# A change to a kernel

A Trainium2 kernel in Tile for eight cores. Each change is traced through the code before it is run; then its result is given, and at the end why.

## The inputs

From the reference program:

~~~python
D_MODEL = 2048
BATCH = 1
SEQ = 256
DEPTH = 2
N_MEM = 256
GRID_W = 64
HEAD_DIM = 128
MIX_WIDTH = D_MODEL
MEM_HEADS = 4
MEM_WIDTH = MEM_HEADS * HEAD_DIM
TOK_WIDTH = MIX_WIDTH - MEM_WIDTH
CHUNK = 128
A_GROUPS = TOK_WIDTH // HEAD_DIM
A_GROUP_DIM = HEAD_DIM
Q_HEADS = TOK_WIDTH // HEAD_DIM
KV_HEADS = 4
Q_PER_KV = Q_HEADS // KV_HEADS
KV_WIDTH = KV_HEADS * HEAD_DIM
Q_BLOCK = 128
ROPE_THETA = 10000.0
ROPE_PAIRS = HEAD_DIM // 4
D_FF = ((8 * D_MODEL // 3 + 255) // 256) * 256
N_MIXERS = 2
N_A = (DEPTH + 1) // 2
N_B = DEPTH // 2
EPS = 1e-6
kernel_name = "hybrid_gmlp_axial_gqa_memory_encoder"
_drawn_inputs = setup_float32
def setup_float32(seed: int = 0) -> dict:
    key = jax.random.key(0)
    ks = jax.random.split(key, 20)
    f32 = jnp.float32
    def nrm(k, shape, fan_in):
        return jax.random.normal(k, shape, f32) * (fan_in ** -0.5)
    def gain(k, shape):
        return 1.0 + 0.02 * jax.random.normal(k, shape, f32)
    return {
        "x": jax.random.normal(ks[0], (BATCH, SEQ, D_MODEL), f32),
        "mem": jax.random.normal(ks[1], (BATCH, N_MEM, D_MODEL), f32),
        "g_mix": gain(ks[2], (DEPTH, D_MODEL)),
        "g_ffn": gain(ks[3], (DEPTH, D_MODEL)),
        "w_in_a": nrm(ks[4], (N_A, D_MODEL, 2 * TOK_WIDTH + MEM_WIDTH), D_MODEL),
        "g_v_a": gain(ks[5], (N_A, TOK_WIDTH)),
        "w_spatial": nrm(ks[6], (N_A, A_GROUPS, CHUNK, CHUNK), CHUNK),
        "b_spatial": 0.02 * jax.random.normal(ks[7], (N_A, A_GROUPS, CHUNK), f32),
        "w_in_b": nrm(ks[8], (N_B, D_MODEL, TOK_WIDTH + 2 * KV_WIDTH + MEM_WIDTH), D_MODEL),
        "g_q_b": gain(ks[9], (N_B, HEAD_DIM)),
        "g_k_b": gain(ks[10], (N_B, HEAD_DIM)),
        "g_mem": gain(ks[11], (DEPTH, D_MODEL)),
        "w_mem_kv": nrm(ks[12], (DEPTH, D_MODEL, 2 * MEM_WIDTH), D_MODEL),
        "g_mq": gain(ks[13], (DEPTH, HEAD_DIM)),
        "g_mk": gain(ks[14], (DEPTH, HEAD_DIM)),
        "w_out": nrm(ks[15], (DEPTH, MIX_WIDTH, D_MODEL), MIX_WIDTH),
        "w_gate_up": nrm(ks[16], (DEPTH, D_MODEL, 2 * D_FF), D_MODEL),
        "w_down": nrm(ks[17], (DEPTH, D_FF, D_MODEL), D_FF),
    }
def setup_float32(seed=0):
    import zlib
    import numpy as np
    out = dict(_drawn_inputs(seed))
    spreads = {}
    factors = {'g_mix': 3.162,
     'g_ffn': 3.025,
     'g_v_a': 4.681,
     'b_spatial': 4.845,
     'g_q_b': 8.0,
     'g_k_b': 8.0,
     'g_mem': 8.0,
     'g_mq': 8.0,
     'g_mk': 8.0}
    for name, (base, spread) in spreads.items():
        noise = np.random.default_rng([zlib.crc32(name.encode()), seed]).standard_normal(out[name].shape)
        drawn = base * np.exp(spread * noise) if base else spread * noise
        out[name] = __import__('jax').numpy.asarray(drawn.astype(out[name].dtype))
    for name, factor in factors.items():
        out[name] = (out[name] * factor).astype(out[name].dtype)
    return out
def setup_inputs():
    return {k: jnp.asarray(v).astype(jnp.bfloat16) for k, v in setup_float32(0).items()}
~~~

## The kernel

This version passes the check below. Parts that the changes do not touch are left out, as marked.

~~~python
import numpy as np
import concourse.bass as bass
from concourse import mybir
from concourse.masks import make_identity
AX = ("core_a", "core_b", "hbm")
GROUPS = [list(range(8))]
BF = mybir.dt.bfloat16
F32 = mybir.dt.float32
H = mybir.dt.float16
AF = mybir.ActivationFunctionType
ALU = mybir.AluOpType
EPS = 1e-6
PACE_US = 2.4
DEP = mybir.DependencyInfo(mybir.DependencyClass.Sync, mybir.DependencyReason.DATA)
D = 2048
# ... lines 16 to 18 left out
FT = ((0, 128), (128, 128), (256, 128), (384, 112), (496, 112), (608, 96))
# ... lines 20 to 38 left out
def kernel(tc, ins, outs):
    nc = tc.nc
    out = outs[0]
    ve, se, te, gp = nc.vector, nc.scalar, nc.tensor, nc.gpsimd
    pid = nc.sync.partition_id()
    j = nc.sync.snap(pid // 2)
    par = nc.sync.snap(pid % 2)
    vpid = nc.vector.partition_id()
    vj = nc.vector.snap(vpid // 2)
    vpar = nc.vector.snap(vpid % 2)
    vp64 = nc.vector.snap(vpar * 64)
    vp128 = nc.vector.snap(vpar * 128)
    vp256 = nc.vector.snap(vpar * 256)
    vq256 = nc.vector.snap(256 - vp256)
# ... lines 53 to 59 left out
    ):
        def mm(name="mm"):
            return mmp.tile([128, 512], F32, name=name, tag="mm")
        def tr(cols=512, dt=H):
            return trp.tile([128, cols], dt, name="tr", tag="tr")
# ... lines 65 to 68 left out
        def wload(out, in_, us=None):
            d = nc.sync.dma_start(out=out, in_=in_)
            if us is None:
                us = 2.0 / 333e3
                for v in out.shape:
                    us *= v
                if 2 * out.shape[-1] < 512:
                    us *= 2
            start = paced[-1][1] if paced else 0.0
            for (_, e, prev) in reversed(paced):
                if e <= start - PACE_US:
                    tc.add_manual_dep(d.ins, prev.ins.name, DEP, reason="pace")
                    break
            while held:
                tc.add_manual_dep(d.ins, held.pop().ins.name, DEP, reason="hold")
            paced.append((start, start + us, d))
            return d
# ... lines 86 to 105 left out
        wa = kview(ins["w_in_a"][0])
        w_in_a = wp.tile([128, 16, 640], BF, name="w_in_a", tag="w_in", bufs=1)
        def load_in_a(k0, k1):
            for (o, n, off) in ((0, 256, pid * 192), (256, 256, pid * 192 + 1536), (512, 128, j * 128 + 3072)):
                d = wload(w_in_a[:, k0:k1, o:o + n], wa[:, k0:k1, bass.ds(off, n)])
# ... lines 111 to 118 stand in the diff
        def load_kv(l):
            t = wp.tile([128, 2, 1024], BF, name=f"w_kv{l}", tag="w_kv", bufs=1)
            for i in range(2):
                wload(t[:, i, :], ins["w_mem_kv"][l][128 * i:128 * i + 128, :])
            return t
        w_kv = [load_kv(0), None]
        def load_wout(l):
            t = wp.tile([128, 16, 256], BF, name=f"w_out{l}", tag="w_out", bufs=1)
            v = t[:].rearrange("p (r s) c -> p r s c", s=2)
            w = ins["w_out"][l]
            if l == 0:
                tok = w[0:1536, :].rearrange("(r s) c -> s r c", s=192)
# ... lines 131 to 144 stand in the diff
            o, n = CH[ci]
            t = gu[l].get((ci, kh, gi)) or wp.tile([128, 8, 384], BF, name=f"gu{l}_{ci}{gi}{kh}", tag="gu", bufs=7)
            for k in ks:
                wload(t[:, k:k + 4, 0:n], src[:, 8 * kh + k:8 * kh + k + 4, bass.ds(pid * FL + (gi * FF + o), n)])
            gu[l][ci, kh, gi] = t
        GU = [(ci, gi, kh) for ci in range(2) for gi in range(2) for kh in range(2)]
# ... lines 151 to 161 left out
        ident_h = cp.tile([128, 128], H, name="ident_h")
        ve.tensor_copy(out=ident_h[:], in_=ident[:])
        ident_f = cp.tile([128, 128], F32, name="ident_f")
        ve.tensor_copy(out=ident_f[:], in_=ident[:])
# ... lines 166 to 171 left out
        eps_t = cp.tile([128, 1], F32, name="eps_t")
# ... lines 173 to 175 left out
        def keep(n):
            p = mm()
            for _ in range(n):
                te.matmul(p[:], lhsT=ident[:], rhs=wk[:], start=True, stop=True)
        def power(o, s, w):
            gp.tensor_tensor(out=o, in0=s, in1=neghalf[:, 0:w], op=ALU.pow)
        def sum8(o, in_, n):
# ... lines 183 to 198 stand in the diff
                sem = cc.sems[nsem[0]]
                nsem[0] += 1
                pat = "R p f -> S p R f" if kind == "repeat" else "R p S f -> S p R f"
                inc = cc.remote_dma_broadcast_einops(dst[:], src[:], remote_sem=sem, **{kind: pat})
                cc.wait_inc(sem, inc, acquire=[dst[:]])
            def stats(ev, name, col=128):
                r = ap.tile([128, 1], F32, name=name, bufs=2)
                sum8(r[:], ev[:, :, col], D)
                power(r[:], r[:], 1)
                r2 = ap.tile([128, 1], F32, name=name + "s", bufs=2)
                ve.tensor_scalar(out=r2[:], in0=r[:], scalar1=128.0 ** -0.5, scalar2=None, op0=ALU.mult)
                return r, r2
            def xtile(ev, kt):
                R, i = divmod(kt, 2)
                return ev[:, R, 64 * i:64 * i + 64].bitcast(H)
# ... lines 214 to 216 left out
            def own_stats(own, h, pay_t):
                junk = ap.tile([128, 256], BF, name="junk", bufs=2)
# ... lines 219 to 233 left out
            for h in range(2):
                for jt in range(2):
                    last = ve.tensor_scalar(out=pays[h][1][:, 128 * jt:128 * jt + 128], in0=xp[h][:, 128 * jt:128 * jt + 128],
# ... lines 237 to 240 left out
            gate = load_in_a(4, 8)
# ... lines 242 to 250 left out
            for i in range(2):
                ve.tensor_scalar(out=mgT[:, 0, i, :], in0=mT[:, 256 * i:256 * i + 256], scalar1=gM[:, i:i + 1],
                                 scalar2=None, op0=ALU.mult)
            mss = ap.tile([128, 2], F32, name="mss")
            for h in range(2):
                junk = ap.tile([128, 256], BF, name="junk", bufs=2)
                se.activation(out=junk[:], in_=m_own[:, h, :], func=AF.Square, accum_out=mss[:, h:h + 1])
# ... lines 258 to 264 stand in the diff
                    for i in range(2):
                        te.matmul(ps[n][:], lhsT=mgT[:, l, i, 128 * h:128 * h + 128], rhs=w_kv[l][:, i, 512 * n:512 * n + 512],
# ... lines 267 to 288 stand in the diff
            gcomb = cp.tile([128, 2], F32, name="gcomb")
            p = tr(512, BF)
            te.transpose(p[:, 0:4], rows_q[:], ident[0:4, 0:4])
            te.transpose(p[:, 4:8], rows_f[:], ident[0:4, 0:4])
            gqk_m = cp.tile([128, 4], F32, name="gqk_m")
# ... lines 294 to 308 left out
            rows_v = cp.tile([1, 192], BF, name="rows_v")
            nc.sync.dma_start(out=rows_v[:], in_=ins["g_v_a"][0][bass.ds(pid * 192, 192)].rearrange("(o f) -> o f", o=1))
            ind_d = nc.inline_tensor(np.repeat(np.eye(2, dtype=np.float32), 128, axis=1), name="ind2")
            ind_f = cp.tile([2, 192], F32, name="ind_f")
            nc.sync.dma_start(out=ind_f[:], in_=ind_d[:, bass.ds(par * 64, 192)])
# ... lines 314 to 329 stand in the diff
                if jt == 0:
                    state["pay"] = payload()
                    state["sq"] = ap.tile([128, 2, 128], BF, name="sq", bufs=2)
                pay_t, pay = state["pay"]
                xs = xT[:, jt, 128 * h:128 * h + 128]
                ve.tensor_tensor(out=xs, in0=xs, in1=src, op=ALU.add)
                se.activation(out=state["sq"][:, jt, :], in_=xs, func=AF.Square)
                last = ve.tensor_scalar(out=pay[:, 128 * jt:128 * jt + 128], in0=xs,
                                        scalar1=gT[:, gcol + jt:gcol + jt + 1], scalar2=None, op0=ALU.mult)
                def fin():
                    p = tr(2, F32)
                    for i in range(2):
                        te.matmul(p[:, 0:1], lhsT=state["sq"][:, i, :], rhs=ones[:], start=(i == 0), stop=(i == 1))
                    c = se.activation(out=pay_t[:, 128:129], in_=p[:, 0:1], func=AF.Copy)
                    bcast(ev, pay_t)
                    return c
                return last, fin
            rmem = []
            def mem_take(l):
# ... lines 349 to 360 stand in the diff
                                  accum_out=ss[:, h:h + 1])
# ... lines 362 to 368 stand in the diff
                for h in range(2):
                    ve.tensor_scalar(out=kh[:, h, :], in0=p[:, 256 * h:256 * h + 128], scalar1=rmem[h][0][:],
                                     scalar2=ss[:, h:h + 1], op0=ALU.mult, op1=ALU.mult)
                return kh
            def mem_keys_t(l, kh):
                kmT = ap.tile([128, 2, 128], H, name="kmT", bufs=2)
# ... lines 375 to 380 left out
            def probs(parts, scs, n):
                sm = ap.tile([128, n], F32, name=f"sm{n}", bufs=2)
                nb = ap.tile([128, n], F32, name=f"nb{n}", bufs=2)
                prs = []
                i = 0
                for s, k in parts:
                    ve.tensor_reduce(out=nb[:, i:i + k], in_=s.rearrange("p (a b) -> p a b", a=k),
                                     axis=mybir.AxisListType.X, op=ALU.max)
# ... lines 389 to 395 stand in the diff
                        i += 1
                return prs, sm
            def norm_diag(sm, i):
                dg = ap.tile([128, 128], H, name="dg", bufs=4)
                ve.tensor_scalar(out=dg[:], in0=ident_h[:], scalar1=sm[:, i:i + 1], scalar2=None, op0=ALU.mult)
                return dg
            def out_proj(l, h, gcol, other=None, oat=12):
                state = {}
                for jt in range(2):
                    p = mm()
                    for kt in range(16):
                        R, i = divmod(kt, 2)
                        if other and (jt, kt) == (0, oat):
                            other()
                        te.matmul(p[:, 0:128], lhsT=w_out[l][:, kt, 128 * jt:128 * jt + 128],
                                  rhs=evmix[h][:, R, 128 * i:128 * i + 128], start=(kt == 0), stop=(kt == 15))
                    last = send_x(h, jt, state, gcol, evx[1][h], p[:, 0:128])
                return last
            def gate_up(l, ci, h, ev, r, between=None):
                n = CH[ci][1]
                ps = [mm(), mm()]
                for gi in range(2):
                    if gi and between:
                        between()
# ... lines 420 to 426 stand in the diff
                def send():
                    p = tr()
                    for i in range(3):
                        o, w = FT[3 * ci + i]
                        te.transpose(p[0:w, 128 * i:128 * i + 128], a[:, o - CH[ci][0]:o - CH[ci][0] + w], ident_h[:])
                    if ci == 0:
                        ve.tensor_copy(out=aT[h][0][:], in_=p[:, 0:384])
# ... lines 434 to 440 stand in the diff
                    for R in range(8):
                        yield i, R, FT[3 * ci + i][1]
            def down_x(l, h, jt, ci, p, other=None):
                for n, (i, R, kk) in enumerate(ftiles(ci)):
# ... lines 445 to 494 left out
                junk = ap.tile([128, 256], BF, name="junk", bufs=2)
# ... lines 496 to 510 left out
            junk = ap.tile([128, 128], BF, name="junkv", bufs=1)
# ... lines 512 to 520 left out
            for h in range(2):
                t = tr()
                te.transpose(t[:, 0:128], ub[h][:, 0:128], ident_h[:])
                te.transpose(t[0:64, 128:256], ub[h][:, 128:192], ident_h[:])
                tus.append(t)
            pv = mm()
            te.matmul(pv[:, 0:192], lhsT=row1[:], rhs=rows_v[:], start=True, stop=True)
            keep(6)
# ... lines 529 to 535 stand in the diff
            for h in range(2):
                t = tus[h]
                u = ap.tile([128, 256], H, name="uT", bufs=2)
# ... lines 539 to 541 left out
            mp = [ap.tile([128, 256], H, name="mp", bufs=2) for h in range(2)]
# ... lines 543 to 551 left out
            for h in range(2):
                dg = norm_diag(sm, h)
# ... lines 554 to 563 left out
            for h in range(2):
# ... lines 565 to 575 left out
                last = se.activation(out=mp[h][64:128, 128:256], in_=pm[64:128, 0:128], func=AF.Copy)
# ... lines 577 to 582 left out
            pk1 = [mem_kv(1, 0)]
            last, fin = out_proj(0, 0, 4)
            hold(last)
            load_gu(0, *GU[3], ks=(4,))
            last, fin = out_proj(0, 1, 4, fin)
            hold(last)
# ... lines 589 to 614 stand in the diff
            send()
            warm(AF.Exp)
            st = {}
            down_x(0, 0, 1, 0, pa[1])
            down_x(0, 0, 0, 1, pa[0])
            send_x(0, 0, st, 2, evx[0][0], pa[0][:, 0:128])
            down_x(0, 0, 1, 1, pa[1])
            _, fin = send_x(0, 1, st, 2, evx[0][0], pa[1][:, 0:128])
            st = {}
            for jt in range(2):
                p = mm()
                down_x(0, 1, jt, 0, p, fin if jt == 0 else None)
                down_x(0, 1, jt, 1, p)
# ... lines 628 to 634 stand in the diff
                p = mm()
# ... lines 636 to 829 stand in the diff
            wd[1] = load_wd(1)
            keep(2)
            fin()
            r3 = [stats(evx[1][h], f"rx{h}") for h in range(2)]
            xtok = ap.tile([128, 2, 256], F32, name="xtok", tag="yt")
            def mid1():
                for h in range(2):
                    p = tr(256, F32)
                    for jt in range(2):
                        te.transpose(p[:, 128 * jt:128 * jt + 128], xT[:, jt, 128 * h:128 * h + 128], ident_f[:])
# ... lines 840 to 846 stand in the diff
                evf = evx[0][h][:, :, 0:128].bitcast(BF)
                nc.sync.dma_start(out=out[0, 128 * h:128 * h + 128, :].rearrange("p (r f) -> p r f", r=8), in_=evf)
            send = ffn_up(1, evx[1], r3, mid1)
            p = mm()
# ... lines 851 to 854 left out
            ps = [mm(), mm()]
# ... lines 856 to 861 left out
~~~

## The check

Each version is built for the chip and then run in the instruction-level simulator with its race detector on. The run must end, and the outputs must be finite and agree with the reference within bounds. A version can fail by a data race, a semaphore race, a deadlock, NaN or inf, wrong values, a read of memory that it has not written, or a refusal by the build. The simulator fills memory that was never written with NaN and refuses most reads of bytes that still belong to an earlier tile. Tile gives a tile its slot at its first write; tiles of one tag take their slots in the order in which the code first writes them, while other ready work may be reordered; a deadlock over slots is found when the kernel is built.

## Change 1, to the kernel above

~~~diff
--- before.py
+++ after.py
@@ -111,8 +111,8 @@
             return d
         def load_in_b(t, n0, n1):
             wb = kview(ins["w_in_b"][0])
-            kv = ((384, 128, j * 128 + 1536), (512, 128, j * 128 + 2048))
-            qs = ((0, 256, j * 384 + par * 128), (256, 128, j * 128 + 2560))
+            kv = ((512, 128, j * 128 + 1536), (640, 128, j * 128 + 2048))
+            qs = ((0, 384, j * 384), (384, 128, j * 128 + 2560))
             pieces = [(p, k0) for part in (kv, qs) for k0 in range(0, 16, 4) for p in part]
             for (o, n, off), k0 in pieces[n0:n1]:
                 wload(t[:, k0:k0 + 4, o:o + n], wb[:, k0:k0 + 4, bass.ds(off, n)])
@@ -131,14 +131,14 @@
                 for r in (0, 4):
                     wload(v[:, r:r + 4, 0, :], tok[0:128, r:r + 4])
                 wload(v[0:64, :, 1, :], tok[128:192])
+                wload(t[64:128].rearrange("p (r s) c -> p r s c", s=2)[:, :, 1, :], w[1536:2048, :].rearrange("(r p) c -> p r c", p=64))
             else:
-                tok = w[0:1536, :].rearrange("(m s) c -> s m c", s=384)
-                vm = t[:].rearrange("p (m e s) c -> p m e s c", e=2, s=2)
-                for e in range(2):
-                    wload(vm[:, :, e, 0, :], tok[256 * e:256 * e + 128])
-                for e in range(2):
-                    wload(vm[0:64, :, e, 1, :], tok[128 + 64 * e:192 + 64 * e])
-            wload(v[64:128, :, 1, :], w[1536:2048, :].rearrange("(r p) c -> p r c", p=64))
+                v4 = t[:].rearrange("p (j g) c -> p j g c", g=4)
+                tok = w[0:1536, :].rearrange("(j g p) c -> p j g c", g=3, p=128)
+                for i in range(4):
+                    wload(v4[:, i, 0:3, :], tok[:, i])
+                wload(v4[:, :, 3, :], w[1536:2048, :].rearrange("(j p) c -> p j c", p=128))
+                return t
             return t
         def load_gu(l, ci, gi, kh, ks=(0, 4)):
             src = kview(ins["w_gate_up"][l])
@@ -183,16 +183,18 @@
             jk = ap.tile([128, 8], F32, name="jk8", bufs=2)
             ve.tensor_tensor_reduce(out=jk[:], in0=in_, in1=ones8[:], scale=1.0 / n, scalar=EPS, op0=ALU.mult, op1=ALU.add,
                                     accum_out=o)
-        evx = [[ap.tile([128, 8, 129], F32, name=f"evx{b}{h}") for h in range(2)] for b in range(2)]
-        evm = [ap.tile([128, 8, 97], F32, name=f"evm{h}") for h in range(2)]
-        eva = [[ap.tile([FT[3 * ci][1], 8, 384], H, name=f"eva{h}{ci}") for ci in range(2)] for h in range(2)]
+        evx0 = ap.tile([128, 2, 8, 129], F32, name="evx0")
+        evx = [[evx0[:, h] for h in range(2)], [ap.tile([128, 8, 129], F32, name=f"evx1{h}") for h in range(2)]]
+        evm = [ap.tile([128, 8, 128], F32, name=f"evm{h}") for h in range(2)]
+        eva = [[ap.tile([128, 8, 384], H, name=f"eva{h}{ci}") for ci in range(2)] for h in range(2)]
         evmix = [e[0][:].rearrange("p r f -> p (r f)")[:, 0:2048].rearrange("p (r f) -> p r f", r=8) for e in eva]
+        xsel = eva[0][1][:].rearrange("p r f -> p (r f)")[:, 0:2048]
         aT = [[ap.tile([FT[3 * ci][1], 384], H, name=f"aT{h}{ci}") for ci in range(2)] for h in range(2)]
         for h in range(2):
             gp.memset(aT[h][1][96:112, 256:384], 0.0)
         evrv = [ap.tile([128, 8, 1], F32, name=f"evrv{h}") for h in range(2)]
         xT = ap.tile([128, 2, 256], F32, name="xT")
-        shared = [t[:] for t in (*evx[0], *evx[1], *evm, *evrv, *eva[0], *eva[1])]
+        shared = [t[:] for t in (evx0, *evx[1], *evm, *evrv, *eva[0], *eva[1])]
         with tc.collective(replica_groups=GROUPS, shared_outs=shared, sems=29) as cc:
             nsem = [0]
             def bcast(dst, src, kind="repeat"):
@@ -258,7 +260,7 @@
             for i in range(2):
                 se.activation(out=mgT[:, 1, i, :], in_=mT[:, 256 * i:256 * i + 256], func=AF.Copy, scale=gM[:, 2 + i:3 + i])
             def mem_kv(l, h, between=None):
-                pk = ap.tile([128, 8, 97], F32, name="pk", tag="pd", bufs=2)
+                pk = ap.tile([128, 8, 128], F32, name="pk", tag="pd", bufs=2)
                 pq = pk[:].bitcast(H).rearrange("p (j q) c -> p j q c", q=2)
                 ps = [mm(), mm()]
                 for n in range(2):
@@ -267,22 +269,29 @@
                                   start=(i == 0), stop=(i == 1))
                 if between:
                     between()
-                c = gp.tensor_copy(out=pk[:, :, 96], in_=mss[:, h:h + 1].to_broadcast([128, 8]))
-                if l == 0 and h == 0:
-                    tc.add_manual_dep(c.ins, gate.ins.name, DEP, reason="the weights first")
+                if l == 0:
+                    c = gp.tensor_copy(out=pk[:, :, 96], in_=mss[:, h:h + 1].to_broadcast([128, 8]))
+                    if h == 0:
+                        tc.add_manual_dep(c.ins, gate.ins.name, DEP, reason="the weights first")
                 k4 = ps[0][:].rearrange("p (j c) -> p j c", j=4)
                 ve.tensor_copy(out=pq[:, :, 0, 0:128], in_=k4)
                 se.activation(out=pq[:, :, 1, 0:128], in_=k4, func=AF.Copy)
+                if l == 1:
+                    v4 = ps[1][:].rearrange("p (j c) -> p j c", j=4)
+                    ve.tensor_copy(out=pq[:, :, 0, 128:256], in_=v4)
+                    se.activation(out=pq[:, :, 1, 128:256], in_=v4, func=AF.Copy)
+                    return pk
                 v4 = ps[1][:].rearrange("p (j q c) -> p j q c", j=4, q=2)
                 if h == 0:
                     ve.tensor_copy(out=pq[:, :, :, 128:192], in_=v4)
                 else:
                     se.activation(out=pq[:, :, :, 128:192], in_=v4, func=AF.Copy)
                 return pk
-            def mem_send(h, pk):
-                bcast(evm[h], pk, "rearrange")
-            for h in range(2):
-                mem_send(h, mem_kv(0, h))
+            def mem_send(l, h, pk):
+                n = 128 if l else 97
+                bcast(evm[h][:, :, 0:n], pk[:, :, 0:n], "rearrange")
+            for h in range(2):
+                mem_send(0, h, mem_kv(0, h))
             for h in range(2):
                 se.activation(out=xT[:, :, 128 * h:128 * h + 128], in_=xp[h][:, 0:256].rearrange("p (a b) -> p a b", a=2),
                               func=AF.Copy)
@@ -314,16 +323,18 @@
             w_out = [load_wout(0), None]
             w_kv[1] = load_kv(1)
             rope_d = nc.inline_tensor(rope_tables(), name="rope_tab")
-            rt = ap.tile([128, 2, 2, 2, 32], F32, name="rt")
+            rt = ap.tile([128, 3, 2, 2, 32], F32, name="rt", tag="yt")
             rows_b = cp.tile([1, 2, 128], BF, name="rows_b")
             nc.sync.dma_start(out=rows_b[:, 0, :], in_=ins["g_q_b"][:, :])
             nc.sync.dma_start(out=rows_b[:, 1, :], in_=ins["g_k_b"][:, :])
             gqk = cp.tile([128, 2, 128], BF, name="gqk")
-            rtab = cp.tile([128, 2, 2, 3, 128], H, name="rtab")
+            rtab = cp.tile([128, 3, 2, 2, 128], H, name="rtab")
             gu = [{}, {}]
             for g in GU[:2]:
                 load_gu(0, *g)
-            wload(rt[:].rearrange("p h a b f -> p h a (b f)"), rope_d[:, :, :].rearrange("(h p) a d -> p h a d", p=128), 0.4)
+            rv_ = rt[:].rearrange("p h a b f -> p h a (b f)")
+            wload(rv_[:, 0:2], rope_d[:, :, :].rearrange("(h p) a d -> p h a d", p=128), 0.4)
+            wload(rv_[:, 2], rope_d[bass.ds(par * 128, 128), :, :], 0.2)
             row1 = cp.tile([1, 128], BF, name="row1")
             ve.memset(row1[:], 1.0)
             def send_x(h, jt, state, gcol, ev, src):
@@ -349,12 +360,13 @@
                 if not rmem:
                     rmem.extend(stats(evm[h], f"rmem{h}", 96) for h in range(2))
                 p = mm()
+                nc_ = 128 if l else 96
                 for h in range(2):
                     for R in range(8):
-                        te.matmul(p[:, 256 * h:256 * h + 192], lhsT=ident_h[:], rhs=evm[h][:, R, 0:96].bitcast(H),
+                        te.matmul(p[:, 256 * h:256 * h + 2 * nc_], lhsT=ident_h[:], rhs=evm[h][:, R, 0:nc_].bitcast(H),
                                   start=(R == 0), stop=(R == 7))
                 ss = ap.tile([128, 2], F32, name="kms", bufs=1)
-                vm = ap.tile([128, 2, 64], H, name="vm", bufs=2)
+                vm = ap.tile([128, 2, 2 * nc_ - 128], H, name=f"vm{l}")
                 junk = ap.tile([128, 256], BF, name="junk", bufs=2)
                 for h in range(2):
                     se.activation(out=junk[:, 0:128], in_=p[:, 256 * h:256 * h + 128], func=AF.Square, scale=rmem[h][1][:],
@@ -362,7 +374,7 @@
                 se.activation(out=ss[:], in_=ss[:], func=AF.Identity, bias=eps_t[:])
                 power(ss[:], ss[:], 2)
                 for h in range(2):
-                    se.activation(out=vm[:, h, :], in_=p[:, 256 * h + 128:256 * h + 192], func=AF.Copy, scale=rmem[h][0][:])
+                    se.activation(out=vm[:, h, :], in_=p[:, 256 * h + 128:256 * h + 2 * nc_], func=AF.Copy, scale=rmem[h][0][:])
                 return p, ss, vm
             def mem_keys(l, p, ss):
                 kh = ap.tile([128, 2, 128], H, name="kmh", bufs=1)
@@ -389,7 +401,7 @@
                     ve.scalar_tensor_tensor(out=nb[:, i:i + k], in0=nb[:, i:i + k], scalar=-1.0, in1=scs[:, i:i + k],
                                             op0=ALU.mult, op1=ALU.mult)
                     for q in range(k):
-                        pr = ap.tile([128, 256], H, name="pr", bufs=6)
+                        pr = ap.tile([128, 256], H, name="pr", bufs=4)
                         se.activation(out=pr[:], in_=s[:, 256 * q:256 * q + 256], func=AF.Exp, scale=scs[:, i:i + 1],
                                       bias=nb[:, i:i + 1], accum_out=sm[:, i:i + 1])
                         prs.append(pr)
@@ -420,7 +432,7 @@
                     for kt in range(16):
                         te.matmul(ps[gi][:, 0:n], lhsT=xtile(ev, kt), rhs=gu[l][ci, kt // 8, gi][:, kt % 8, 0:n],
                                   start=(kt == 0), stop=(kt == 15))
-                s = ap.tile([128, 384], H, name="s", bufs=2)
+                s = ap.tile([128, 384], H, name="s", tag="pd", bufs=2)
                 a = ap.tile([128, 384], H, name="a", bufs=2)
                 se.activation(out=s[:, 0:n], in_=ps[0][:, 0:n], func=AF.Silu, scale=r[0][:])
                 ve.scalar_tensor_tensor(out=a[:, 0:n], in0=ps[1][:, 0:n], scalar=r[0][:], in1=s[:, 0:n], op0=ALU.mult, op1=ALU.mult)
@@ -434,7 +446,7 @@
                     else:
                         ve.tensor_copy(out=aT[h][1][0:112, 0:256], in_=p[0:112, 0:256])
                         se.activation(out=aT[h][1][0:96, 256:384], in_=p[0:96, 256:384], func=AF.Copy)
-                    bcast(eva[h][ci], aT[h][ci])
+                    bcast(eva[h][ci][0:FT[3 * ci][1]], aT[h][ci])
                 return send
             def ftiles(ci):
                 for i in range(3):
@@ -529,7 +541,7 @@
             scq = ssq
             prs, sm = probs([(s[:], 2)], scq, 2)
             for h in range(2):
-                t = ap.tile([128, 192], F32, name="vg", bufs=2)
+                t = ap.tile([128, 192], F32, name="vg", tag="red", bufs=2)
                 ve.tensor_tensor(out=t[:], in0=vg[h][:], in1=pv[:, 0:192], op=ALU.mult)
                 vg[h] = t
             uT = []
@@ -589,26 +601,25 @@
             for g in GU[4:]:
                 load_gu(0, *g)
             wd = [load_wd(0), None]
-            w_in_b = wp.tile([128, 16, 640], BF, name="w_in_b", tag="w_in", bufs=1)
+            w_in_b = wp.tile([128, 16, 768], BF, name="w_in_b", tag="w_in", bufs=1)
             load_in_b(w_in_b, 0, 10)
             pk1.append(mem_kv(1, 1, fin))
             r1 = [stats(evx[1][h], f"rx{h}") for h in range(2)]
             for h in range(2):
-                mem_send(h, pk1[h])
+                mem_send(1, h, pk1[h])
             def mid0():
                 p = mm()
                 te.matmul(p[:, 0:256], lhsT=row1[:], rhs=rows_b[:].rearrange("o a d -> o (a d)"), start=True, stop=True)
                 ve.tensor_copy(out=gqk[:].rearrange("p a d -> p (a d)"), in_=p[:, 0:256])
-                for i in range(3):
-                    g4 = gqk[:, i // 2, :].rearrange("p (b s f) -> p b s f", b=2, s=2)
-                    for h in range(2):
-                        c4 = rtab[:, h, 0, i, :].rearrange("p (b s f) -> p b s f", b=2, s=2)
-                        s4 = rtab[:, h, 1, i, :].rearrange("p (b s f) -> p b s f", b=2, s=2)
-                        for s_ in range(2):
-                            ve.tensor_tensor(out=c4[:, :, s_, :], in0=rt[:, h, 0], in1=g4[:, :, s_, :], op=ALU.mult)
-                        ve.scalar_tensor_tensor(out=s4[:, :, 0, :], in0=rt[:, h, 1], scalar=-1.0, in1=g4[:, :, 1, :],
-                                                op0=ALU.mult, op1=ALU.mult)
-                        ve.tensor_tensor(out=s4[:, :, 1, :], in0=rt[:, h, 1], in1=g4[:, :, 0, :], op=ALU.mult)
+                for h, i in ((0, 0), (1, 0), (2, 0), (2, 1)):
+                    g4 = gqk[:, 0 if h == 2 else 1, :].rearrange("p (b s f) -> p b s f", b=2, s=2)
+                    c4 = rtab[:, h, 0, i, :].rearrange("p (b s f) -> p b s f", b=2, s=2)
+                    s4 = rtab[:, h, 1, i, :].rearrange("p (b s f) -> p b s f", b=2, s=2)
+                    for s_ in range(2):
+                        ve.tensor_tensor(out=c4[:, :, s_, :], in0=rt[:, h, 0], in1=g4[:, :, s_, :], op=ALU.mult)
+                    ve.scalar_tensor_tensor(out=s4[:, :, 0, :], in0=rt[:, h, 1], scalar=-1.0, in1=g4[:, :, 1, :],
+                                            op0=ALU.mult, op1=ALU.mult)
+                    ve.tensor_tensor(out=s4[:, :, 1, :], in0=rt[:, h, 1], in1=g4[:, :, 0, :], op=ALU.mult)
             send = ffn_up(0, evx[1], r1, mid0)
             pa = [mm(), mm()]
             down_x(0, 0, 0, 0, pa[0])
@@ -628,7 +639,6 @@
                 last, finB = send_x(1, jt, st, 2, evx[0][1], p[:, 0:128])
             hold(last)
             load_in_b(w_in_b, 10, 16)
-            rx2 = [stats(evx[0][0], "rx0")]
             kT = ap.tile([128, 2, 128], H, name="kT")
             vt = ap.tile([128, 2, 128], H, name="vt")
             def z_kv(h, others={}):
@@ -636,194 +646,191 @@
                 for kt in range(16):
                     if kt in others:
                         others[kt]()
-                    te.matmul(p[:, 0:256], lhsT=xtile(evx[0][h], kt), rhs=w_in_b[:, kt, 384:640], start=(kt == 0), stop=(kt == 15))
+                    te.matmul(p[:, 0:256], lhsT=xtile(evx[0][h], kt), rhs=w_in_b[:, kt, 512:768], start=(kt == 0), stop=(kt == 15))
                 return p
-            def z_q(h, others={}):
+            def z_q(q, others={}):
                 p = mm()
                 for kt in range(16):
                     if kt in others:
                         others[kt]()
-                    te.matmul(p[:, 0:384], lhsT=xtile(evx[0][h], kt), rhs=w_in_b[:, kt, 0:384], start=(kt == 0), stop=(kt == 15))
+                    te.matmul(p[:, 0:256], lhsT=xsel[:, 128 * kt:128 * kt + 128], rhs=w_in_b[:, kt, 256 * q:256 * q + 256],
+                              start=(kt == 0), stop=(kt == 15))
                 return p
-            def rope(h, y, i0, i1, yt):
+            rx2 = ap.tile([128, 2, 2], F32, name="rx2")
+            def stats1(h):
+                sum8(rx2[:, h, 0:1], evx0[:, h, :, 128], D)
+                power(rx2[:, h, 0:1], rx2[:, h, 0:1], 1)
+                ve.tensor_scalar(out=rx2[:, h, 1:2], in0=rx2[:, h, 0:1], scalar1=128.0 ** -0.5, scalar2=None, op0=ALU.mult)
+            def rope(h, y, n, out):
+                yt = ap.tile([128, 2, 128 * n], H, name=f"yt{n}", bufs=3 - n)
                 yr, t2 = yt[:, 0], yt[:, 1]
-                ve.tensor_tensor(out=yr.rearrange("p a b -> p (a b)"), in0=y,
-                                 in1=rtab[:, h, 0, i0:i1, :].rearrange("p a b -> p (a b)"), op=ALU.mult)
+                ve.tensor_tensor(out=yr, in0=y, in1=rtab[:, h, 0, 0:n, :].rearrange("p a b -> p (a b)"), op=ALU.mult)
                 y4 = y.rearrange("p (b s f) -> p b s f", s=2, f=32)
-                t4 = t2.rearrange("p i (b s f) -> p (i b) s f", s=2, f=32)
-                s4 = rtab[:, h, 1, i0:i1, :].rearrange("p i (b s f) -> p (i b) s f", s=2, f=32)
+                t4 = t2.rearrange("p (b s f) -> p b s f", s=2, f=32)
+                s4 = rtab[:, h, 1, 0:n, :].rearrange("p i (b s f) -> p (i b) s f", s=2, f=32)
                 for s_ in range(2):
                     ve.tensor_tensor(out=t4[:, :, s_, :], in0=y4[:, :, 1 - s_, :], in1=s4[:, :, s_, :], op=ALU.mult)
+                ve.tensor_tensor(out=out, in0=yr, in1=t2, op=ALU.add)
             def elem_k(h, p):
-                r, r2 = rx2[h]
+                r, r2 = rx2[:, h, 0:1], rx2[:, h, 1:2]
                 sk = ap.tile([128, 1], F32, name="ssk", bufs=2)
                 junk = ap.tile([128, 256], BF, name="junk", bufs=2)
-                se.activation(out=junk[:, 0:128], in_=p[:, 0:128], func=AF.Square, scale=r2[:], accum_out=sk[:])
+                se.activation(out=junk[:, 0:128], in_=p[:, 0:128], func=AF.Square, scale=r2, accum_out=sk[:])
                 se.activation(out=sk[:], in_=sk[:], func=AF.Identity, bias=eps_t[:])
                 power(sk[:], sk[:], 1)
-                yt = ap.tile([128, 2, 1, 128], H, name="yk")
-                rope(h, p[:, 0:128], 2, 3, yt)
-                se.activation(out=vt[:, h, :], in_=p[:, 128:256], func=AF.Copy, scale=r[:])
-                qk = ap.tile([128, 3, 128], H, name="qk", bufs=2)
-                ve.tensor_tensor(out=yt[:, 0, 0, :], in0=yt[:, 0, 0, :], in1=yt[:, 1, 0, :], op=ALU.add)
-                ve.tensor_scalar(out=qk[:, 2, :], in0=yt[:, 0, 0, :], scalar1=r[:], scalar2=sk[:], op0=ALU.mult, op1=ALU.mult)
-                return qk
-            def rope_q(h, qr, qk):
-                yt = ap.tile([128, 2, 2, 128], H, name="yt", tag="yq", bufs=2)
-                rope(h, qr[:, 0:256], 0, 2, yt)
-                ve.tensor_tensor(out=qk[:, 0:2, :], in0=yt[:, 0], in1=yt[:, 1], op=ALU.add)
+                kk = ap.tile([128, 128], H, name="kk", bufs=2)
+                rope(h, p[:, 0:128], 1, kk[:])
+                se.activation(out=vt[:, h, :], in_=p[:, 128:256], func=AF.Copy, scale=r)
+                ve.tensor_scalar(out=kk[:], in0=kk[:], scalar1=r, scalar2=sk[:], op0=ALU.mult, op1=ALU.mult)
+                return kk
+            def trans_k(h, kk):
+                t = tr()
+                te.transpose(t[:, 0:128], kk[:], ident_h[:])
+                ve.tensor_copy(out=kT[:, h, :], in_=t[:, 0:128])
             def raw_q(p):
-                qr = ap.tile([128, 384], H, name="qr", bufs=2)
-                se.activation(out=qr[:], in_=p[:, 0:384], func=AF.Copy)
+                qr = ap.tile([128, 256], H, name="qr", bufs=2)
+                se.activation(out=qr[:], in_=p[:, 0:256], func=AF.Copy)
                 return qr
-            def squares(h, qr, cs, ss=None):
-                ss = ss or ap.tile([128, 3], F32, name="ssq3", bufs=2)
+            def rope_q(q, qr):
+                qk = ap.tile([128, 256], H, name="qk", bufs=2)
+                n = 2 - q
+                rope(2, qr[:, 0:128 * n], n, qk[:, 0:128 * n])
+                return [qk[:, 0:128], (qk, qr)[q][:, 128:256]]
+            def squares(qr):
+                ss = ap.tile([128, 2], F32, name="ssq2", bufs=2)
                 junk = ap.tile([128, 256], BF, name="junk", bufs=2)
-                for c in cs:
-                    se.activation(out=junk[:, 0:128], in_=qr[:, 128 * c:128 * c + 128], func=AF.Square, scale=rx2[h][1][:],
-                                  accum_out=ss[:, c:c + 1])
-                if cs[-1] == 2:
-                    se.activation(out=ss[:], in_=ss[:], func=AF.Identity, bias=eps_t[:])
-                    power(ss[:], ss[:], 3)
+                for c in range(2):
+                    sl = qr[:, 128 * c:128 * c + 128]
+                    ve.tensor_tensor_reduce(out=junk[:, 0:128], in0=sl, in1=sl, scale=rr[:], scalar=EPS, op0=ALU.mult,
+                                            op1=ALU.add, accum_out=ss[:, c:c + 1])
+                power(ss[:], ss[:], 2)
                 return ss
-            def q_scale(h, ss):
-                sc = ap.tile([128, 3], F32, name="sc3", bufs=2)
-                ve.tensor_scalar(out=sc[:], in0=ss[:], scalar1=rx2[h][1][:], scalar2=None, op0=ALU.mult)
-                return sc
-            def trans_k(h, qk):
+            def trans_q(qk):
                 t = tr()
-                te.transpose(t[:, 0:128], qk[:, 2, :], ident_h[:])
-                ve.tensor_copy(out=kT[:, h, :], in_=t[:, 0:128])
-            def trans_q(h, qk, qm):
-                t = tr()
-                te.transpose(t[:, 0:128], qk[:, 0, :], ident_h[:])
-                te.transpose(t[:, 128:256], qk[:, 1, :], ident_h[:])
-                te.transpose(t[:, 256:384], qm[:], ident_h[:])
-                qT = ap.tile([128, 3, 128], H, name="qT", bufs=2)
-                se.activation(out=qT[:].rearrange("p a b -> p (a b)"), in_=t[:, 0:384], func=AF.Copy)
+                for i in range(2):
+                    te.transpose(t[:, 128 * i:128 * i + 128], qk[i], ident_h[:])
+                qT = ap.tile([128, 2, 128], H, name="qT", bufs=2)
+                se.activation(out=qT[:].rearrange("p a b -> p (a b)"), in_=t[:, 0:256], func=AF.Copy)
                 return qT
-            def scores(qT):
-                s, s2 = mm(), mm()
+            def scores(q, qT):
+                s = mm()
                 for i in range(2):
-                    te.matmul(s[:, 256 * i:256 * i + 256], lhsT=qT[:, i, :], rhs=kT[:].rearrange("p a b -> p (a b)"),
+                    keys = kmT1 if (q, i) == (1, 1) else kT
+                    te.matmul(s[:, 256 * i:256 * i + 256], lhsT=qT[:, i, :], rhs=keys[:].rearrange("p a b -> p (a b)"),
                               start=True, stop=True)
-                te.matmul(s2[:, 0:256], lhsT=qT[:, 2, :], rhs=kmT1[:].rearrange("p a b -> p (a b)"), start=True, stop=True)
-                return s, s2
-            def maxes(parts, scf):
-                nb = ap.tile([128, 3], F32, name="nb3", bufs=2)
-                i = 0
-                for s, k in parts:
-                    ve.tensor_reduce(out=nb[:, i:i + k], in_=s.rearrange("p (a b) -> p a b", a=k),
-                                     axis=mybir.AxisListType.X, op=ALU.max)
-                    if i == 0:
-                        sc = scf()
-                    ve.scalar_tensor_tensor(out=nb[:, i:i + k], in0=nb[:, i:i + k], scalar=-1.0, in1=sc[:, i:i + k],
-                                            op0=ALU.mult, op1=ALU.mult)
-                    i += k
-                return nb, sc
-            def exps(parts, sc, nb):
-                sm = ap.tile([128, 3], F32, name="sm3", bufs=2)
+                return s
+            def maxes(s, ss):
+                nb = ap.tile([128, 2], F32, name="nb2b", bufs=2)
+                ve.tensor_reduce(out=nb[:], in_=s[:].rearrange("p (a b) -> p a b", a=2), axis=mybir.AxisListType.X, op=ALU.max)
+                sc = ap.tile([128, 2], F32, name="sc2", bufs=2)
+                ve.tensor_scalar(out=sc[:], in0=ss[:], scalar1=rsel[:, 0, 1:2], scalar2=None, op0=ALU.mult)
+                ve.scalar_tensor_tensor(out=nb[:], in0=nb[:], scalar=-1.0, in1=sc[:], op0=ALU.mult, op1=ALU.mult)
+                return sc, nb
+            def exps(s, sc, nb):
+                sm = ap.tile([128, 2], F32, name="sm2b", bufs=2)
                 prs = []
-                for s, k in parts:
-                    for q in range(k):
-                        i = len(prs)
-                        pr = ap.tile([128, 256], H, name="pr", bufs=6)
-                        se.activation(out=pr[:], in_=s[:, 256 * q:256 * q + 256], func=AF.Exp, scale=sc[:, i:i + 1],
-                                      bias=nb[:, i:i + 1], accum_out=sm[:, i:i + 1])
-                        prs.append(pr)
+                for i in range(2):
+                    pr = ap.tile([128, 256], H, name="pr", bufs=4)
+                    se.activation(out=pr[:], in_=s[:, 256 * i:256 * i + 256], func=AF.Exp, scale=sc[:, i:i + 1],
+                                  bias=nb[:, i:i + 1], accum_out=sm[:, i:i + 1])
+                    prs.append(pr)
                 return prs, sm
             def norm_t(prs, sm):
                 ve.reciprocal(out=sm[:], in_=sm[:])
-                pa, pb = tr(512, F32), tr(512, F32)
-                for i in range(3):
+                pa = tr(512, F32)
+                for i in range(2):
                     dg = norm_diag(sm, i)
                     for kc in range(2):
-                        o = (pa, pb)[i // 2][:, 256 * (i % 2) + 128 * kc:256 * (i % 2) + 128 * kc + 128]
-                        te.matmul(o, lhsT=prs[i][:, 128 * kc:128 * kc + 128], rhs=dg[:], start=True, stop=True)
-                pT = ap.tile([128, 3, 2, 128], H, name="pT3", bufs=2)
-                se.activation(out=pT[:, 2].rearrange("p a b -> p (a b)"), in_=pb[:, 0:256], func=AF.Copy)
-                return pT, pa
-            def norm_copy(pT, pa):
-                ve.tensor_copy(out=pT[:, 0].rearrange("p a b -> p (a b)"), in_=pa[:, bass.ds(vp256, 256)])
-                ve.tensor_copy(out=pT[:, 1].rearrange("p a b -> p (a b)"), in_=pa[:, bass.ds(vq256, 256)])
-                return pT
-            def values(pT):
+                        o = 256 * kc + 128 * i
+                        te.matmul(pa[:, o:o + 128], lhsT=prs[i][:, 128 * kc:128 * kc + 128], rhs=dg[:], start=True, stop=True)
+                return pa
+            def values(q, pT):
                 p = mm()
-                for kc in range(2):
-                    te.matmul(p[:, 0:128], lhsT=vt[:, kc, :], rhs=pT[:, 0, kc, :], start=(kc == 0), stop=(kc == 1))
-                for kc in range(2):
-                    te.matmul(p[64:128, 128:256], lhsT=vm1[:, kc, :], rhs=pT[:, 2, kc, :], start=(kc == 0), stop=(kc == 1))
-                for kc in range(2):
-                    te.matmul(p[0:64, 128:256], lhsT=vh[:, kc, :], rhs=pT[:, 1, kc, :], start=(kc == 0), stop=(kc == 1))
+                for a, b, v in ((0, 256, vt),) if q == 0 else ((0, 128, vt), (128, 256, vm1)):
+                    for kc in range(2):
+                        te.matmul(p[:, a:b], lhsT=v[:, kc, :], rhs=pT[:, 256 * kc + a:256 * kc + b], start=(kc == 0), stop=(kc == 1))
                 return p
-            def send_mix(h, p):
-                mp = ap.tile([128, 256], H, name="mp", bufs=2)
-                if h == 0:
-                    last = ve.tensor_copy(out=mp[:], in_=p[:, 0:256])
-                else:
-                    last = se.activation(out=mp[:], in_=p[:, 0:256], func=AF.Copy)
-                bcast(evmix[h], mp)
-                return last
+            stats1(0)
             pk0 = z_kv(0, {4: finB})
             w_out[1] = load_wout(1)
             for g in GU[:4]:
                 load_gu(1, *g)
             k0 = elem_k(0, pk0)
             kp1, ks1, vm1 = mem_take(1)
-            rx2.append(stats(evx[0][1], "rx1"))
+            stats1(1)
+            rsel = ap.tile([128, 1, 2], F32, name="rsel")
+            half = bass.ds(vpar, 1)
+            ve.tensor_copy(out=xsel.bitcast(F32).rearrange("p (o r f) -> p o r f", o=1, r=8), in_=evx0[:, half, :, 0:128])
             trans_k(0, k0)
             kh1 = mem_keys(1, kp1, ks1)
+            ve.tensor_copy(out=rsel[:], in_=rx2[:, half, :])
+            rr = ap.tile([128, 1], F32, name="rr")
+            ve.tensor_tensor(out=rr[:], in0=rsel[:, 0, 1:2], in1=rsel[:, 0, 1:2], op=ALU.mult)
             pk1 = z_kv(1)
             k1 = elem_k(1, pk1)
             late = {}
             def mid_k():
                 late["kmT"] = mem_keys_t(1, kh1)
-                late["vh"] = ap.tile([128, 2, 64], H, name="vh")
-                ve.tensor_copy(out=late["vh"][:], in_=vt[:, :, bass.ds(vp64, 64)])
-            pq0 = z_q(0, {10: mid_k})
-            kmT1, vh = late["kmT"], late["vh"]
+                trans_k(1, k1)
+            pq0 = z_q(0, {14: mid_k})
+            kmT1 = late["kmT"]
             qr0 = raw_q(pq0)
-            rope_q(0, qr0, k0)
-            ss0 = squares(0, qr0, (0, 1, 2))
-            def mid_t():
-                trans_k(1, k1)
+            qk0 = rope_q(0, qr0)
+            ss0 = squares(qr0)
             def mid_q():
-                late["qT"] = trans_q(0, k0, qr0[:, 256:384])
+                late["qT"] = trans_q(qk0)
             def mid_s():
-                late["s"] = scores(late["qT"])
-            pq1 = z_q(1, {2: mid_t, 8: mid_q, 12: mid_s})
+                late["s"] = scores(0, late["qT"])
+            pq1 = z_q(1, {8: mid_q, 14: mid_s})
             s0 = late["s"]
-            parts0 = [(s0[0][:], 2), (s0[1][:, 0:256], 1)]
-            nb0, sc0 = maxes(parts0, lambda: q_scale(0, ss0))
+            sc0, nb0 = maxes(s0, ss0)
             qr1 = raw_q(pq1)
-            rope_q(1, qr1, k1)
-            prs0 = exps(parts0, sc0, nb0)
-            r2 = rx2[1][1]
-            rr = ap.tile([128, 1], F32, name="rr")
-            ve.tensor_tensor(out=rr[:], in0=r2[:], in1=r2[:], op=ALU.mult)
-            ss1 = ap.tile([128, 3], F32, name="ssq3", bufs=2)
-            junk = ap.tile([128, 256], BF, name="junk", bufs=2)
-            for c in range(3):
-                sl = qr1[:, 128 * c:128 * c + 128]
-                ve.tensor_tensor_reduce(out=junk[:, 0:128], in0=sl, in1=sl, scale=rr[:], scalar=EPS, op0=ALU.mult,
-                                        op1=ALU.add, accum_out=ss1[:, c:c + 1])
-            power(ss1[:], ss1[:], 3)
-            qT1 = trans_q(1, k1, qr1[:, 256:384])
-            s1 = scores(qT1)
-            nt0 = norm_t(*prs0)
-            parts1 = [(s1[0][:], 2), (s1[1][:, 0:256], 1)]
-            nb1, sc1 = maxes(parts1, lambda: q_scale(1, ss1))
-            keep(4)
-            p0 = values(norm_copy(*nt0))
-            prs1 = exps(parts1, sc1, nb1)
-            send_mix(0, p0)
+            prs0 = exps(s0, sc0, nb0)
+            qk1 = rope_q(1, qr1)
+            ss1 = squares(qr1)
+            qT1 = trans_q(qk1)
+            pa0 = norm_t(*prs0)
+            s1 = scores(1, qT1)
+            pT0 = ap.tile([128, 512], H, name="pT3", bufs=2)
+            se.activation(out=pT0[:], in_=pa0[:], func=AF.Copy)
+            sc1, nb1 = maxes(s1, ss1)
+            keep(2)
+            p0 = values(0, pT0)
+            prs1 = exps(s1, sc1, nb1)
+            mp0 = ap.tile([128, 256], H, name="mp", bufs=2)
+            ve.tensor_copy(out=mp0[:], in_=p0[:, 0:256])
+            bcast(evmix[0], mp0)
             warm(AF.Silu)
             keep(2)
-            pT1 = norm_copy(*norm_t(*prs1))
-            p1 = values(pT1)
-            send_mix(1, p1)
-            last, fin = out_proj(1, 0, 6)
-            last, fin = out_proj(1, 1, 6, fin, 0)
+            pa1 = norm_t(*prs1)
+            pT1 = ap.tile([128, 512], H, name="pT3", bufs=2)
+            ve.tensor_copy(out=pT1[:, 0:256], in_=pa1[:, 0:256])
+            se.activation(out=pT1[:, 256:512], in_=pa1[:, 256:512], func=AF.Copy)
+            p1 = values(1, pT1)
+            mp1 = ap.tile([128, 256], H, name="mp", bufs=2)
+            se.activation(out=mp1[:], in_=p1[:, 0:256], func=AF.Copy)
+            bcast(evmix[1], mp1)
+            wo = w_out[1][:].rearrange("p (j g) c -> p j g c", g=4)
+            po = [[mm() for jt in range(2)] for h in range(2)]
+            for h in range(2):
+                for jt in range(2):
+                    for n in range(8):
+                        j4, e = divmod(n, 2)
+                        te.matmul(po[h][jt][:, 0:128], lhsT=wo[:, j4, e, 128 * jt:128 * jt + 128],
+                                  rhs=evmix[0][:, 2 * j4 + h, 128 * e:128 * e + 128], start=(n == 0), stop=False)
+            fin = None
+            for h in range(2):
+                st = {}
+                for jt in range(2):
+                    if h and jt:
+                        fin()
+                    for n in range(8):
+                        j4, e = divmod(n, 2)
+                        te.matmul(po[h][jt][:, 0:128], lhsT=wo[:, j4, 2 + e, 128 * jt:128 * jt + 128],
+                                  rhs=evmix[1][:, 2 * j4 + h, 128 * e:128 * e + 128], start=False, stop=(n == 7))
+                    last, fin_ = send_x(h, jt, st, 6, evx[1][h], po[h][jt][:, 0:128])
+                    if jt:
+                        fin = fin_
             hold(last)
             for g in GU[4:]:
                 load_gu(1, *g)
@@ -840,7 +847,7 @@
                     ve.tensor_copy(out=xtok[:, h, :], in_=p[:])
             def finish(h, p, c0, c1):
                 n = (c1 - c0) // 2
-                fo = ap.tile([128, n], F32, name=f"fo{n}", bufs=2)
+                fo = ap.tile([128, n], F32, name=f"fo{n}", tag="mp", bufs=2)
                 ve.tensor_tensor(out=fo[:].bitcast(BF), in0=p[:, 0:c1 - c0], in1=xtok[:, h, c0:c1], op=ALU.add)
                 bcast(evx[0][h][:, :, c0 // 2:c1 // 2], fo)
             def store(h):
~~~

### Trace

1. The diff, hunk by hunk.
- `load_in_b`: q columns 0:512, kv columns 512:768.
- `load_wout`: layer 1 goes to a (j, g) layout; layer 0 keeps its layout.
- Receive buffers: `evx0` holds both halves, `evm` widens to 128 words, `eva[h][1]` to 128 partitions; `xsel` aliases `eva[0][1]`.
- `mem_kv`, `mem_send`, `mem_take`: layer 1 carries full V, 128 words.
- `rt` and `rtab`: third index for the core's own token half; `rt` gets tag "yt".
- `pr` bufs 4; `s` tag "pd"; `vg` tag "red"; `fo` tag "mp".
- Layer-1 attention: every core of a pair takes one token half and four heads. `po` holds four PSUM tiles.

2. `load_in_b`. `pieces` has 4 × 2 for kv, then 4 × 2 for qs, 16 in all, and the calls take 0:10 and 10:16. Widths are 384+128+128+128 = 768, which matches the tile. `z_kv` reads 512:768. `z_q(0)` reads heads 0 and 1, `z_q(1)` reads head 2 and the memory query. Every column read is loaded.

3. `load_wout`. For layer 0 the moved line views `t[64:128]` as (r s) and takes s=1, the same bytes as `v[64:128, :, 1, :]`. For layer 1, `v4[:, i, 0:3, :]` and `tok[:, i]` are both [128,3,256]; row (3j+g)·128+p is head 3j+g. Slot g=3 takes rows 1536+128j+p. All 16 slots are written.

4. Memory payload. Does layer 1 send unwritten bytes? `pq` is [128,4,2,256] in H. `k4` fills 0:128 for both q, `v4` fills 128:256 for both q, so all 128 words exist. In layer 0, 192 H values are 96 words and word 96 is the copy of `mss`; 0:97 is sent. `rmem` is filled in layer 0 and kept, so losing word 96 in layer 1 harms nothing. `mem_take(1)` uses 256 columns per h, exactly one 512-column bank; group h=0 stops before h=1 starts, so the clear of the bits destroys no open sum.

5. Could the layer-1 payload overwrite an `evm` still read on a peer? `mem_send(1, ...)` follows the `stats` of `evx[1]`, whose arrival needs every peer's mix, which uses `rmem` and `vm`. The `stats` power operation and the sends keep their earlier code order. This closes as far as the printed lines go; the body of the collective object is not printed.

6. `xsel`. Write: `ve.tensor_copy(out=xsel.bitcast(F32)..., in_=evx0[:, half, :, 0:128])`, 8 × 128 words into 1024 words. For kt=0, `xsel[:, 0:128]` is R=0, i=0; for kt=9 it starts at 1152 = 4·256+128; for kt=15 at 1920. These agree with `xtile`. A word with an fp32 NaN exponent needs a high half that is an fp16 NaN, so finite data survives a same-dtype copy.

7. Does a peer's send land in `eva[0][1]` while `xsel` is used? The layer-0 arrival is acquired over `eva[h][ci][0:FT[3 * ci][1]]` and read by `down_x` before `evx0` is complete. A layer-1 arrival requires the peer to hold `evx[1]`, which requires this core's `mp1`, after both `z_q` calls. The chain orders both sides. The same reasoning covers `evmix[0]` = `eva[0][0]` and `evmix[1]` = `eva[1][0]`: a sender needs `kT` of both halves, thus `evx0` of both halves from all cores, sent after their `down_x`.

8. `half = bass.ds(vpar, 1)` on `evx0` and `rx2`: the index is 0 or 1 within extent 2, and only dim 1, an element step, is dynamic, which fits the Trainium skill's SBUF rule that partitions come from dim 0 alone. The reads come after `stats1(1)` and after `finB` in code. Dynamic reads on the vector engine stood in the removed `norm_copy`, so the register form is usable; whether an overlap is treated conservatively is the tracker's matter, and nothing printed contradicts it.

9. Rope. `rtab` is written at (0,0), (1,0), (2,0), (2,1). The k calls read h=0,1 with n=1; the q calls read h=2 with n=2 then n=1. Every read entry is written. Gains: `gqk[:, 0]` for h=2 is q, `gqk[:, 1]` is k. `rv_[:, 2]` is loaded from rows par·128, the same half as `xsel`. `yt2` has one slot and one user; `yt1` has two slots and three users in sequence, each released by the final add.

10. Scale of scores. `rsel[:, 0, 1:2]` is r·128^-0.5, `rr` its square; `squares` seeds EPS and sums z²r²/128. `sc` is `ss` times that factor, and `nb` is −max·sc. The result is the normalised query times 128^-0.5. The closing line is `scalar1=rsel[:, 0, 1:2]`.

11. Values. `norm_t` puts key chunk kc, head i at 256·kc+128·i. `values(0)` reads 256kc:256kc+256 against `vt`; `values(1)` reads the first 128 against `vt`, the next 128 against `vm1`, two groups one after another. All 512 columns of `pT` are written first. The two copies out of `pa1` share a bank across two engines, a collision in the Trainium skill's PSUM page if unordered; Tile serialises same-bank pairs of engines.

12. `po`. Four `mm` tiles are four banks, so the four open groups do not clear each other's bits. Each begins at n=0 with `start`, continues with `start=False`, and stops at n=7 of the second pass. For h=1, j4=3, e=1 the read is R=7, columns 128:256, weight slot (3,1), then (3,3). `mmp`'s buffer count is left out; `p1` and the score tiles are released by copies and exps that do not need `po`, and `send_x` takes only `tr`. Four slots suffice.

13. `fin`. At h=1, jt=1 the h=0 closure runs; afterwards `fin` is the h=1 closure, run later by the existing `fin()`. Each send occurs once. Sends per round: `evx`, `evm`, `evmix`, `eva` counts are unchanged, so `sems=29` still fits.

14. Slots. "pd": `s` waits for `pk1` to be sent, and those sends do not need `s`. "mp": two slots, `fo` at most 512 B if n ≤ 128, released by its broadcast. "yt": `rt` is last read in `mid0`, before `xtok`. Other users of "red" lie in left-out lines; no cycle follows from what is printed. `pr` has two live tiles per stage, so four suffice.

15. Space. Growth is 4096 for `w_in`, 1984 for `evm`, 1984 for `pk`, 256 for `vm`: 8320. Savings are 1024 for `rt`, 1024 for `pr`, 1536 for `s`, up to 1536 for `vg`, about 2800 in attention tiles, and `fo`'s own slots: about the same or more. No overflow is shown.

16. No certain fault was met. The riskiest new access is the local write of `xsel` into a shared receive buffer; it is closed by `bcast(evmix[1], mp1)`, which peers must receive before they can send into `eva[0][1]`. The remaining doubt is the unseen users of "red" and the unseen PSUM slot count. The forecast is that the version passes.

Verdict before the run: it passes the check (chance of passing: 77 in 100).

### Result

The version passed the check.

## Why change 1 passed

A near version read memory that it had not written, or went out of bounds:

~~~text
concourse.bass_interp.WorkerFailure: Worker process crashed during simulation: 1 (exit code 1), 2 (exit code 1), 3 (exit code 1), 4 (exit code 1), 5 (exit code 1), 8 (exit code 1)
Worker 1 raised RuntimeError: Attempt to read data for sbuf tensor w_out0_293 (id: 63) accessed memory that's partially uninitialized
(The other workers' errors are in this exception's `raised`, and on stderr.)
~~~

From that version to this one:

~~~diff
--- before.py
+++ after.py
@@ -132,4 +132,5 @@
                     wload(v[:, r:r + 4, 0, :], tok[0:128, r:r + 4])
                 wload(v[0:64, :, 1, :], tok[128:192])
+                wload(t[64:128].rearrange("p (r s) c -> p r s c", s=2)[:, :, 1, :], w[1536:2048, :].rearrange("(r p) c -> p r c", p=64))
             else:
                 v4 = t[:].rearrange("p (j g) c -> p j g c", g=4)
@@ -811,10 +812,11 @@
             bcast(evmix[1], mp1)
             wo = w_out[1][:].rearrange("p (j g) c -> p j g c", g=4)
-            po = [mm(), mm()]
-            for jt in range(2):
-                for n in range(8):
-                    j4, e = divmod(n, 2)
-                    te.matmul(po[jt][:, 0:256].rearrange("p (h t) -> p h t", h=2), lhsT=wo[:, j4, e, 128 * jt:128 * jt + 128],
-                              rhs=evmix[0][:, 2 * j4:2 * j4 + 2, 128 * e:128 * e + 128], start=(n == 0), stop=False)
+            po = [[mm() for jt in range(2)] for h in range(2)]
+            for h in range(2):
+                for jt in range(2):
+                    for n in range(8):
+                        j4, e = divmod(n, 2)
+                        te.matmul(po[h][jt][:, 0:128], lhsT=wo[:, j4, e, 128 * jt:128 * jt + 128],
+                                  rhs=evmix[0][:, 2 * j4 + h, 128 * e:128 * e + 128], start=(n == 0), stop=False)
             fin = None
             for h in range(2):
@@ -825,7 +827,7 @@
                     for n in range(8):
                         j4, e = divmod(n, 2)
-                        te.matmul(po[jt][:, 128 * h:128 * h + 128], lhsT=wo[:, j4, 2 + e, 128 * jt:128 * jt + 128],
+                        te.matmul(po[h][jt][:, 0:128], lhsT=wo[:, j4, 2 + e, 128 * jt:128 * jt + 128],
                                   rhs=evmix[1][:, 2 * j4 + h, 128 * e:128 * e + 128], start=False, stop=(n == 7))
-                    last, fin_ = send_x(h, jt, st, 6, evx[1][h], po[jt][:, 128 * h:128 * h + 128])
+                    last, fin_ = send_x(h, jt, st, 6, evx[1][h], po[h][jt][:, 0:128])
                     if jt:
                         fin = fin_
~~~

The easiest place to break is layer 0 of `load_wout`. Before the change one common line after the `if`/`else`, `wload(v[64:128, :, 1, :], w[1536:2048, :]...)`, filled the memory rows for both layers. The new `else` branch loads these rows itself through `v4[:, :, 3, :]` and returns, so the common line went; layer 0 then needs its own copy.

In the passing version that copy stands in the `if` branch: `wload(t[64:128].rearrange("p (r s) c -> p r s c", s=2)[:, :, 1, :], w[1536:2048, :]...)`. With `v[:, r:r + 4, 0, :]` for r = 0 and 4, and `v[0:64, :, 1, :]`, it covers all 128 partitions of all 16 slots.

The near version lacks that line. Partitions 64 to 127 of the eight odd slots, 4096 bytes in each of these partitions, are then never written. `out_proj(0, ...)` reads `w_out[l][:, kt, 128 * jt:128 * jt + 128]` on all partitions for kt = 0 to 15, first meeting the gap likely at kt = 1. The message names `w_out0` as "partially uninitialized", which fits; it does not name the instruction. The near version's other differing lines read `w_out[1]`, not that tile.

The rule comes from the check: a version can fail by a read of memory that it has not written, as these matmuls' read of `w_out0` does. What a chip would give there was not run.

The trace in hindsight. The forecast was right. Step 3 decided it: it found the moved line to write "the same bytes as `v[64:128, :, 1, :]`" and all 16 layer-1 slots to be written. The closing step ranked the `xsel` write as riskiest, whereas the near run failed on the weight tile. 

Steps 12, 14 and 15 rested on left-out lines: the PSUM slot count, the other users of "red", and a space total that cannot be formed in full. The pass settles that this version builds and that its slots suffice. Step 8 left the tracking of the dynamic reads open; the detector reported nothing there, which settles nothing about the chip.

To carry over. When a load shared by two branches is moved into them because one branch changes its layout, check that the other branch still writes every partition and slot that its matmuls read.
